# A change to a kernel

A Trainium2 kernel in raw Bass. Each change is traced through the code before it is run; then its result is given, and at the end why.

## The inputs

From the reference program:

~~~python
D_MODEL = 1024
BATCH = 1
SEQ = 256
DEPTH = 1
DEC_BATCH = 8
DEC_SEQ = 8
PAST_LEN = 1024
PAGE_SIZE = 128
GLA_HEADS = 4
GLA_DK = D_MODEL // 2 // GLA_HEADS
GLA_DV = D_MODEL // GLA_HEADS
GLA_LOWRANK = 16
GLA_GATE_NORM = 16.0
GLA_CHUNK = 16
MOBA_HEADS = 8
MOBA_HD = 64
MOBA_BLOCK = 256
MOBA_TOPK = 3
MOBA_QCHUNK = 16
ROPE_THETA = 10000.0
N_EXPERTS = 32
TOP_K = 4
D_FF = D_MODEL
SWIGLU_LIMIT = 7.0
SWIGLU_ALPHA = 1.702
MOE_BLOCK = 128
EPS = 1e-6
GLA_KW = GLA_HEADS * GLA_DK
GLA_VW = GLA_HEADS * GLA_DV
MOBA_W = MOBA_HEADS * MOBA_HD
IN_SPLITS = (GLA_KW, GLA_KW, GLA_VW, GLA_VW, GLA_LOWRANK, MOBA_W, MOBA_W, MOBA_W, D_MODEL, D_MODEL)
IN_WIDTH = 2 * GLA_KW + 2 * GLA_VW + GLA_LOWRANK + 3 * MOBA_W + 2 * D_MODEL
kernel_name = 'hybrid_gla_moba_moe_decode_step'
_drawn_inputs = setup_inputs
def setup_inputs(seed: int = 0) -> dict:
    key = jax.random.key(seed)
    ks = jax.random.split(key, 32)
    n_pages = PAST_LEN // PAGE_SIZE
    n_used = DEC_BATCH * n_pages
    n_pool = n_used + (n_used + 3) // 4
    def nrm(k, shape, scale):
        return jax.random.normal(k, shape, jnp.float32) * scale
    D = D_MODEL
    return {
        'x_prompt': nrm(ks[0], (BATCH, SEQ, D), 1.0),
        'x_sample': nrm(ks[1], (DEC_BATCH, DEC_SEQ, D), 1.0),
        'cache_k': nrm(ks[2], (DEPTH, n_pool, PAGE_SIZE, MOBA_HEADS, MOBA_HD), 1.0),
        'cache_v': nrm(ks[3], (DEPTH, n_pool, PAGE_SIZE, MOBA_HEADS, MOBA_HD), 1.0),
        'state_gla': nrm(ks[4], (DEPTH, DEC_BATCH, GLA_HEADS, GLA_DK, GLA_DV), 1.0),
        'page_table': jax.random.permutation(ks[5], n_pool)[:n_used].reshape(DEC_BATCH, n_pages).astype(jnp.int32),
        'c_prompt': nrm(ks[6], (BATCH, D), 1.0),
        'c_sample': nrm(ks[7], (DEC_BATCH, D), 1.0),
        'w_ada': nrm(ks[8], (DEPTH, D, 6 * D), D ** -0.5),
        'b_ada': nrm(ks[9], (DEPTH, 6 * D), 0.01),
        'g_norm1': 1.0 + nrm(ks[10], (DEPTH, D), 0.02),
        'w_in': nrm(ks[11], (DEPTH, D, IN_WIDTH), D ** -0.5),
        'w_gla_a2': nrm(ks[12], (DEPTH, GLA_LOWRANK, GLA_KW), GLA_LOWRANK ** -0.5),
        'b_gla_a2': nrm(ks[13], (DEPTH, GLA_KW), 0.1),
        'g_gla_head': 1.0 + nrm(ks[14], (DEPTH, GLA_DV), 0.02),
        'w_proj_gla': nrm(ks[15], (DEPTH, GLA_VW, D), GLA_VW ** -0.5),
        'w_proj_moba': nrm(ks[16], (DEPTH, MOBA_W, D), MOBA_W ** -0.5),
        'w_out': nrm(ks[17], (DEPTH, D, D), D ** -0.5),
        'g_norm2': 1.0 + nrm(ks[18], (DEPTH, D), 0.02),
        'w_router': nrm(ks[19], (DEPTH, D, N_EXPERTS), D ** -0.5),
        'b_router': nrm(ks[20], (DEPTH, N_EXPERTS), 0.01),
        'w_gate_up': nrm(ks[21], (DEPTH, N_EXPERTS, D, 2 * D_FF), D ** -0.5),
        'b_gate_up': nrm(ks[22], (DEPTH, N_EXPERTS, 2 * D_FF), 0.01),
        'w_down': nrm(ks[23], (DEPTH, N_EXPERTS, D_FF, D), D_FF ** -0.5),
        'b_down': nrm(ks[24], (DEPTH, N_EXPERTS, D), 0.01),
        'g_final': 1.0 + nrm(ks[25], (D,), 0.02),
    }
def setup_inputs(seed=0):
    import zlib
    import numpy as np
    out = dict(_drawn_inputs(seed))
    spreads = {}
    factors = {'g_norm1': 2.721,
     'g_gla_head': 3.607,
     'b_gate_up': 38.225,
     'b_down': 55.177,
     'g_final': 7.639,
     'g_norm2': 3.526,
     'b_router': 6.247}
    for name, (base, spread) in spreads.items():
        noise = np.random.default_rng([zlib.crc32(name.encode()), seed]).standard_normal(out[name].shape)
        drawn = base * np.exp(spread * noise) if base else spread * noise
        out[name] = __import__('jax').numpy.asarray(drawn.astype(out[name].dtype))
    for name, factor in factors.items():
        out[name] = (out[name] * factor).astype(out[name].dtype)
    return out
~~~

## The kernel

This version passes the check below. Parts that the changes do not touch are left out, as marked.

~~~python
from contextlib import ExitStack
import concourse.bass as bass
from concourse import mybir
F32 = mybir.dt.float32
I32 = mybir.dt.int32
U32 = mybir.dt.uint32
ACT = mybir.ActivationFunctionType
ALU = mybir.AluOpType
AX = mybir.AxisListType.X
P = 128
D = 1024
KD = D // P
NP_TOK, NB, LS = 256, 8, 8
NS_TOK = NB * LS
T = NP_TOK + NS_TOK
TILES = ((0, 128), (128, 128), (256, 64))
GH, DK, DV = 4, 128, 256
CH = 16
MH, HD = 8, 64
PAIRS = MH // 2
PAGE, NPAGES = 128, 8
BLOCK = 256
NBLK = PAGE * NPAGES // BLOCK
NEG = -1e30
GATE_NORM = 16.0
LEVELS = (16, 32, 64)
CLAMP = 38.0 * GATE_NORM
EPS = 1e-6
NE, TOPK = 32, 4
BT = 64
NX = 19
NCOL = 52
FREE = 4096
TAIL = (2, 0, 1)
LIMIT, ALPHA = 7.0, 1.702
C_GQ, C_GK, C_GV, C_GR, C_GA = 0, 512, 1024, 2048, 3072
C_MQ, C_MK, C_MV, C_BA, C_BB = 3088, 3600, 4112, 4624, 5648
SLOT = 4096
RING = 6
PRE = 4
NMEM = 28248
V_BADA, V_G1, V_G2, V_GF, V_BA2, V_GH = 0, 48, 56, 64, 72, 76
NVEC = 78
CST = {}
# ... lines 45 to 50 left out
NCST = _at
# ... lines 52 to 87 left out
    def __init__(self, engine, sem):
        self.engine, self.sem, self.fixed, self.local, self.loop, self.per = engine, sem, 0, 0, None, 0
    def link(self, ins):
        ins.then_inc(self.sem, 1)
        self.local += 1
        done = self.fixed + self.local
        self.engine.wait_ge(self.sem, done if self.loop is None else self.loop * self.per + done)
    def enter(self, loop, per):
        self.fixed, self.local, self.loop, self.per = self.fixed + self.local, 0, loop, per
    def leave(self, times):
        assert self.local == self.per, (self.local, self.per)
        self.fixed, self.local, self.loop = self.fixed + times * self.per, 0, None
def decoder_layer(nc, x_prompt, x_sample, cache_k, cache_v, state_gla, page_table, c_prompt, c_sample,
# ... lines 101 to 103 left out
    with ExitStack() as ctx:
        def sb(name, shape, dt=F32):
            return ctx.enter_context(nc.sbuf_tensor(name, shape, dt))
        def sem(name):
            return ctx.enter_context(nc.semaphore(name))
        h2_rows = nc.dram_tensor("h2_rows", [T, D], F32, kind="Internal").ap()
        y_rows = nc.dram_tensor("y_rows", [T * TOPK * 2, D // 2], F32, kind="Internal").ap()
        ring = sb("ring", [P, RING, SLOT])
        mem = sb("mem", [P, NMEM])
        late = ring[:, PRE:RING, :].rearrange("p a b -> p (a b)")
        def part(base, at, *dims):
            n = 1
            for d in dims:
                n *= d
            v = base[:, at:at + n]
            if len(dims) == 2:
                v = v.rearrange("p (a b) -> p a b", b=dims[1])
            if len(dims) == 3:
                v = v.rearrange("p (a b c) -> p a b c", b=dims[1], c=dims[2])
            return v
        cst = mem[:, 0:NCST]
        def const(name):
            a, n = CST[name]
            return mem[:, a:a + n]
# ... lines 128 to 145 left out
        o_tok = part(mem, g0 + 1024, D)
# ... lines 147 to 174 left out
        colA = part(mem, small + 72, 16)
        colB = part(mem, small + 88, 16)
        colC = part(mem, small + 104, 16)
        colD = part(mem, small + 120, 16)
        eps = part(mem, small + 136, 1)
# ... lines 180 to 194 left out
        tmp = part(late, 7840, 320)
# ... lines 196 to 199 left out
        bias = [part(mem, m0, 3072), part(mem, m0 + 3072, 3072)]
# ... lines 201 to 247 left out
        ps = ctx.enter_context(nc.psum_tensor("ps", [P, 8, 512], F32))
# ... lines 249 to 252 left out
        dve_step, act_step, eps_sb = sem("dve_step"), sem("act_step"), sem("eps_sb")
# ... lines 254 to 261 left out
        o_sq, o_norm, ot_ps, ot_sb = (sem(n) for n in ("o_sq", "o_norm", "ot_ps", "ot_sb"))
# ... lines 263 to 283 left out
        N_ADA = [[0, 1, 2, 3], [7, 9, 11, 13], [15, 17, 19, 20]]
        N_GQ, N_GK, N_TM, N_GR = 4, 5, (6, 8, 10, 12, 14), (16, 18)
        N_S0, N_BA, N_CACHE, N_PROJ = 21, 23, 27, 43
        N_PRE = 48
# ... lines 288 to 319 left out
        def item(n):
            return ring[:, n % PRE, :].rearrange("p (a b) -> p a b", b=512)
        def wait_item(eng, n):
            eng.wait_ge(land[n % PRE], landed[n])
# ... lines 324 to 327 left out
        def _(sp):
# ... lines 329 to 371 left out
            for half in range(2):
                sp.wait_ge(s_new, 2 * GH + 8 * GH)
                n = N_S0 + half
                sp.dma_start(gla_sample[0, 4 * half:4 * half + 4].rearrange("b h k v -> k (b h) v"),
                             ring[:, n % PRE, :].rearrange("p (b n) -> p b n", n=DV)).then_inc(s0_used, 16)
                sp.wait_ge(s0_used, 16 * (half + 1))
            for n in range(N_S0 + PRE, N_CACHE):
                load(n)
            sp.wait_ge(pt_in, 16)
            def key_pages(b, par):
                n = N_CACHE + 2 * par
                for j in range(NPAGES):
                    page = sp.value_load(ptab[0:1, bass.ds(b * NPAGES + j, 1)], min_val=0, max_val=cache_k.shape[1] - 1)
                    sp.dma_start(item(n)[:, j, :], k_pages[bass.ds(page, 1)].rearrange("o s n -> s (o n)")).then_inc(land[n % PRE], 16)
# ... lines 386 to 396 left out
            def expert_slot(e, s):
                if s < PRE:
                    sp.dma_start(ring[:, s, :].rearrange("p (k n) -> p k n", k=2),
                                 w_gate_up[0, bass.ds(e, 1), 2 * P * s:2 * P * (s + 1), :].rearrange("o (k p) n -> p (o k) n", p=P)).then_inc(land[s], 16)
                else:
                    k = s - PRE
                    sp.dma_start(ring[:, s, :].rearrange("p (k n) -> p k n", k=4),
                                 w_down[0, bass.ds(e, 1), 4 * P * k:4 * P * (k + 1), :].rearrange("o (k p) n -> p (o k) n", p=P)).then_inc(land[s], 16)
            def expert_bias(e, par):
                sp.dma_start(bias[par][0:1, 0:2 * D], b_gate_up[0, bass.ds(e, 1), :]).then_inc(b_land[par], 16)
                sp.dma_start(bias[par][0:1, 2 * D:3 * D], b_down[0, bass.ds(e, 1), :]).then_inc(b_land[par], 16)
            for s in range(PRE):
                sp.wait_ge(*used[N_PRE - PRE + s])
# ... lines 410 to 422 left out
            def expert_loads(e):
                for s in range(RING):
                    sp.wait_ge(slot_used, e * RING + (s + 1 - RING))
                    expert_slot(e, s)
# ... lines 427 to 460 left out
        def _(pe):
            mm = nc.tensor.matmul
            def tr(out, in_, n=P):
                return nc.tensor.transpose(out, in_, ident[0:n, 0:n])
# ... lines 465 to 482 left out
            def ada(g, q):
                if q == 0 and g:
                    pe.wait_ge(mod_done, g)
                elif q == 0:
                    pe.wait_ge(cT_sb, 1)
                wait_item(pe, N_ADA[g][q])
                w = ring[:, N_ADA[g][q] % PRE, :].rearrange("p (k n) -> p k n", k=2)
                for k in range(2):
                    for j in range(4):
                        last = mm(ps[32 * j:32 * j + 32, 6, :], scT[:, 2 * q + k, :], w[:, k, 512 * j:512 * j + 512],
                                  start=q == 0 and k == 0, stop=q == 3 and k == 1)
                last.then_inc(ada_ps, 1)
            def ada_rows(g):
                pe.wait_ge(mod_rows, g + 1)
                for c in range(4):
                    last = tr(ps[:, 7, c * P:(c + 1) * P], mod_sb[:, c * P:(c + 1) * P])
                last.then_inc(modT_ps, 1)
# ... lines 500 to 502 left out
            def fm_free(n):
                if n >= 3:
                    pe.wait_ge(fm_sb, n - 2)
                    if 13 <= n - 3 < 21:
                        pe.wait_ge(gr_sb, n - 15)
            def fm(n, w, M=P):
                fm_free(n)
                for k in range(KD):
                    if n == 0:
                        pe.wait_ge(h_done, k + 1)
                    last = mm(ps[0:M, n % 3, 0:T], w[:, k, :], hT[:, k, :], start=k == 0, stop=k == KD - 1)
                last.then_inc(fm_ps, 1)
            def fm_item(n0, it):
                wait_item(pe, it)
                for m in range(4):
                    fm(n0 + m, item(it)[:, :, m * P:(m + 1) * P])
# ... lines 519 to 527 left out
            for c in range(5):
                wait_item(pe, N_TM[c])
                for t, (t0, n) in enumerate(TILES):
# ... lines 531 to 539 left out
                    last.then_inc(tm_ps, 1)
                    if c == 4 and t == 0:
                        ada_rows(1)
                if c < 4:
# ... lines 544 to 566 left out
            def att_scores(u):
                t, h = divmod(u, GH)
                cols = slice(t * P, (t + 1) * P)
                if u:
                    pe.wait_ge(att_sb, u)
                for j, (kk, qq) in enumerate(((ekT, eqT), (elT, e0T), (k32, q32), (k64, q64))):
                    last = mm(ps[:, 4, j * P:(j + 1) * P], kk[:, h, cols], qq[:, h, cols], start=True, stop=True)
                last.then_inc(att_ps, 1)
            def o_and_delta(u):
                t, h = divmod(u, GH)
                values = v_tok[:, t, h * DV:(h + 1) * DV]
                pe.wait_ge(att_sb, u + 1)
                if u >= 2:
                    pe.wait_ge(o_norm, u - 1)
                if t:
                    pe.wait_ge(s_new, h + 1)
                    pe.wait_ge(q128_sb, 1)
                    mm(ps[:, 5 + u % 2, 0:DV], q128[:, h, P:2 * P], state[:, h, :], start=True, stop=False)
                mm(ps[:, 5 + u % 2, 0:DV], att[:, u % 2, :], values, start=t == 0, stop=True).then_inc(o_part, 1)
                pe.wait_ge(kt_sb, 1)
                if u >= 2:
                    pe.wait_ge(s_new, u - 1)
                mm(ps[:, u % 2, 0:DV], k_tok[:, t, h * DK:(h + 1) * DK], values, start=True, stop=True).then_inc(d_ps, 1)
            def o_transposes(t):
                n = TILES[t][1]
                pe.wait_ge(o_norm, GH * (t + 1))
                if t:
                    pe.wait_ge(ot_sb, t)
                for m in range(KD):
                    last = tr(ps[:, 7 if m < 4 else 2, (m % 4) * n:(m % 4 + 1) * n], o_tok[0:n, m * P:(m + 1) * P], n)
                last.then_inc(ot_ps, 1)
            att_scores(0)
# ... lines 599 to 605 left out
            for h in range(GH):
# ... lines 607 to 616 left out
                pe.wait_ge(qm_sb, h + 1)
                pe.wait_ge(o_norm, u - 1)
                values = v_tok[:, 2, h * DV:(h + 1) * DV]
                mm(ps[0:n, 5 + u % 2, 0:DV], att[:, u % 2, 0:n], values, start=True, stop=False)
                def delta(c):
                    pe.wait_ge(s_new, max(2 * GH, x0 + c - 2))
                    if h == 0 and c == 2:
                        pe.wait_ge(ot_sb, 2)
                    mm(ps[:, (8 * h + c) % 3, 0:DV], km[:, h % 2, c, :], values, start=True, stop=True).then_inc(d_ps, 1)
                delta(0)
                delta(1)
                for c in range(8):
                    prior = ring[:, (N_S0 + c // 4) % PRE, ((c % 4) * GH + h) * DV:((c % 4) * GH + h + 1) * DV]
                    mm(ps[0:n, 5 + u % 2, 0:DV], qm[:, h % 2, c, :], prior, start=False, stop=c == 7).then_inc(o_part, 1)
                    if c < 6:
                        delta(c + 2)
# ... lines 633 to 635 left out
            def gate_job(n):
                it, m = N_BA + (n - 29) // 4, (n - 29) % 4
                wait_item(pe, it)
                if n >= 31:
                    pe.wait_ge(fm_sb, n - 1)
                for k in range(KD):
                    last = mm(ps[:, n % 2, 0:T], item(it)[:, k, m * P:(m + 1) * P], hT[:, k, :], start=k == 0, stop=k == KD - 1)
                last.then_inc(fm_ps, 1)
            def prompt_scores(h):
                p, q0 = h // 2, HD * (h % 2)
                if h >= 2:
                    pe.wait_ge(ms_max, h - 1)
                bank = 2 + h % 2
                mm(ps[:, bank, 0:128], mqT[q0:q0 + HD, p, 0:128], mkT[q0:q0 + HD, p, 0:128], start=True, stop=True)
                mm(ps[:, bank, 128:384], mqT[q0:q0 + HD, p, 128:256], mkT[q0:q0 + HD, p, 0:256], start=True, stop=True).then_inc(ms_ps, 1)
            def prompt_probs(h):
                pe.wait_ge(ms_exp, h + 1)
                if h >= 2:
                    pe.wait_ge(mt_sb, h - 1)
                for j in range(3):
                    last = tr(ps[:, 4 + h % 2, j * P:(j + 1) * P], pexp[:, h % 2, j * P:(j + 1) * P])
                last.then_inc(mt_ps, 1)
            def prompt_values(h):
                pe.wait_ge(mt_sb, h + 1)
                if h >= 2:
                    pe.wait_ge(mo_sb, h - 1)
                bank, hs = 6 + h % 2, slice(h * HD, (h + 1) * HD)
                mm(ps[:, bank, 0:HD], ptp[:, h % 2, 0:P], mv_tok[:, 0, hs], start=True, stop=True)
                mm(ps[:, bank, HD:2 * HD], ptp[:, h % 2, P:2 * P], mv_tok[:, 0, hs], start=True, stop=False)
                mm(ps[:, bank, HD:2 * HD], ptp[:, h % 2, 2 * P:3 * P], mv_tok[:, 1, hs], start=False, stop=True).then_inc(mo_ps, 1)
# ... lines 666 to 680 left out
            def probs_copied(n):
                pe.wait_ge(cp_a, n)
                pe.wait_ge(cp_d, n)
            def cache_keys(b, half, par):
                nk = N_CACHE + 2 * par
                pe.wait_ge(land[nk % PRE], half * (16 * NPAGES) + landed[nk])
                for jj in range(2 * PAIRS):
                    p, f = divmod(jj, 2)
                    if jj >= 4:
                        pe.wait_ge(kt2_sb, b * 8 + jj - 3)
                    for q in range(4):
                        last = tr(ps[:, jj % 4, q * P:(q + 1) * P], item(nk)[:, 4 * f + q, p * P:(p + 1) * P])
                    last.then_inc(kt2_ps, 1)
            def cache_scores(b):
                pe.wait_ge(kt2_sb, b * 8 + 8)
                pe.wait_ge(q_sb, b + 1)
                for f in range(2):
                    for p in range(PAIRS):
                        mm(ps[32 * p:32 * p + 32, 4 + f, :], qs[:, p, :], kTs[:, p, 512 * f:512 * f + 512], start=True, stop=True)
                for p in range(PAIRS):
                    last = mm(ps[32 * p:32 * p + 32, 6, 0:NS_TOK], qs[:, p, :], mkT[:, p, NP_TOK:T], start=True, stop=True)
                last.then_inc(cs_ps, 1)
            def cache_probs(b, keys_before):
                pe.wait_ge(kt2_sb, keys_before)
                pe.wait_ge(cs_exp, b + 1)
                for j in range(NPAGES):
                    last = tr(ps[:, j // 4, (j % 4) * P:(j % 4 + 1) * P], pex[:, j * P:(j + 1) * P])
                last = tr(ps[0:NS_TOK, 2, 0:P], pex[:, PAGE * NPAGES:])
                last.then_inc(cp_ps, 1)
            def cache_values(b, half, par):
                nv = N_CACHE + 2 * par + 1
                pe.wait_ge(v_land[par], (half + 1) * (16 * NPAGES))
                for j in range(NPAGES + 1):
                    for p in range(PAIRS):
                        if j < NPAGES:
                            last = mm(ps[32 * p:32 * p + 32, 7, 0:P], pts[:, j, 32 * p:32 * p + 32], item(nv)[:, j, p * P:(p + 1) * P],
                                      start=j == 0, stop=False)
                        else:
                            last = mm(ps[32 * p:32 * p + 32, 7, 0:P], pto[:, 32 * p:32 * p + 32],
                                      mv_tok[:, 2, p * P:(p + 1) * P], start=False, stop=True)
                last.then_inc(co_ps, 1)
            def cache_out(b):
                pe.wait_ge(co_sb, b + 1)
                tr(ps[:, 7, 0:P], osm).then_inc(cot_ps, 1)
            def square_sum(k):
                pe.wait_ge(sq2_sb, k + 1)
                last = mm(ps[:, 4, 0:T], ones, sq[:, k, :], start=k == 0, stop=k == KD - 1)
                if k == KD - 1:
                    last.then_inc(ss2_ps, 1)
# ... lines 730 to 749 left out
            def cache_turn(b, half, par):
                cache_scores(b)
                probs_copied(b)
                cache_keys(b + 1, half + par, 1 - par)
                pe.wait_ge(cot_sb, b)
                cache_values(b - 1, half + par - 1, 1 - par)
                cache_probs(b, b * 8 + 15)
                cache_out(b - 1)
# ... lines 758 to 823 left out
            def xe_transposes(par, n, gathered):
                pe.wait_ge(x_land[par], gathered)
                pe.sem_inc(turns, 1)
                for k in range(KD):
                    last = tr(ps[:, par, k * BT:(k + 1) * BT], x_in[par][0:BT, k * P:(k + 1) * P], BT)
                last.then_inc(xe_ps, 1)
            def gate_up_bias(par, biases):
                pe.wait_ge(b_land[par], biases)
                for q in range(4):
                    out = ps[64 * (q % 2):64 * (q % 2) + 64, 2 + 2 * (q // 2) + par, :]
                    mm(out, const("row0"), bias[par][:, 512 * q:512 * q + 512], start=True, stop=False)
            def gate_up(par, n, weights):
                pe.wait_ge(xe_sb, n + 1)
                for s in range(PRE):
                    pe.wait_ge(land[s], weights + land0[s])
                    w = ring[:, s, :].rearrange("p (k n) -> p k n", k=2)
                    for k in range(2):
                        for q in range(4):
                            out = ps[64 * (q % 2):64 * (q % 2) + 64, 2 + 2 * (q // 2) + par, :]
                            last = mm(out, xeT[par][:, 2 * s + k, :], w[:, k, 512 * q:512 * q + 512], start=False, stop=s == 3 and k == 1)
                    last.then_inc(slot_used, 1)
            def down(par, n, weights):
# ... lines 846 to 849 left out
                for f in range(2):
                    mm(ps[64 * f:64 * f + 64, 7, :], const("row0"), bias[par][:, 2048 + 512 * f:2560 + 512 * f], start=True, stop=False)
                pe.wait_ge(at_sb, n + 1)
                for s in range(2):
                    pe.wait_ge(land[PRE + s], weights)
                    w = ring[:, PRE + s, :].rearrange("p (k n) -> p k n", k=4)
                    for k in range(4):
                        for f in range(2):
                            last = mm(ps[64 * f:64 * f + 64, 7, :], actT[:, k, s, :], w[:, k, 512 * f:512 * f + 512], start=False, stop=s == 1 and k == 3)
                    last.then_inc(slot_used, 1)
            pe.wait_ge(ix_done, 1)
# ... lines 861 to 880 left out
        def _(act):
            a = nc.scalar
            act.wait_ge(c_in, 32)
            a.activation(cexp[0:9, :], craw[0:9, :], ACT.Exp, scale=-1.0).then_inc(c_exp, 1)
            for k in range(KD):
                act.wait_ge(xT_ps, k + 1)
# ... lines 887 to 889 left out
            act.wait_ge(ss_ps, 1)
            a.activation(rstd, ps[:, 5, 0:T], ACT.Sqrt, scale=1.0 / D, bias=eps).then_inc(rms_sb, 1)
            def shifted(shift, before):
                for k in range(KD):
                    act.wait_ge(hp_sb, before + k + 1)
                    a.activation(hT[:, k, 0:NP_TOK], hT[:, k, 0:NP_TOK], ACT.Identity, bias=modT[:, shift, k, 0:1]).then_inc(h_done, 1)
            shifted(0, 0)
            for n in range(13):
                act.wait_ge(fm_ps, n + 1)
                bank = ps[:, n % 3, 0:T]
                if n == 0:
                    a.copy(gaT[0:16, :], bank[0:16, :]).then_inc(fm_sb, 1)
                elif n < 5:
                    a.copy(gqT[:, n - 1, :], bank).then_inc(fm_sb, 1)
                elif n < 9:
                    a.copy(gkT[:, n - 5, :], bank).then_inc(fm_sb, 1)
                else:
                    h = n - 9
                    a.activation(elT[:, h, :], bank, ACT.Identity, bias=vT[:, V_BA2 + h:V_BA2 + h + 1]).then_inc(fm_sb, 1)
            act.wait_ge(gla_d, 1)
            a.activation(eqT, eqT, ACT.Exp).then_inc(act_step, 1)
            act.wait_ge(act_step, 1)
            a.activation(eqT, eqT, ACT.Ln, bias=1.0).then_inc(gla_a, 1)
            act.wait_ge(gla_d, 3)
            a.activation(ekT, eqT, ACT.Exp, scale=-1.0 / GATE_NORM).then_inc(act_step, 1)
            act.wait_ge(act_step, 2)
            a.activation(eqT, eqT, ACT.Exp, scale=1.0 / GATE_NORM).then_inc(act_step, 1)
            a.activation(e0T, bT, ACT.Exp, scale=1.0 / GATE_NORM).then_inc(gla_a, 1)
            act.wait_ge(gla_d, 4)
            a.activation(elT, elT, ACT.Exp, scale=1.0 / GATE_NORM).then_inc(gla_a, 1)
            for n in range(13, 21):
                act.wait_ge(fm_ps, n + 1)
                a.activation(grT[:, n - 13, :], ps[:, n % 3, 0:T], ACT.Sigmoid).then_inc(fm_sb, 1)
            for n in range(21, 29):
                act.wait_ge(fm_ps, n + 1)
                which, p = divmod(n - 21, 4)
                a.copy((mqT, mkT)[which][:, p, :], ps[:, n % 3, 0:T]).then_inc(fm_sb, 1)
            act.wait_ge(kt_ps, 1)
            a.copy(k_tok[:, 0, :], ps[:, 2, :])
            a.copy(k_tok[:, 1, :], ps[:, 7, :]).then_inc(kt_sb, 1)
            for t, (t0, n) in enumerate(TILES):
                for h in range(GH):
                    u = GH * t + h
                    act.wait_ge(o_part, u + 1 if t < 2 else 2 * GH + 8 * h + 8)
                    if u:
                        act.wait_ge(o_sq, u)
                        act.wait_ge(o_norm, u)
                    a.activation(tmp[0:n, 0:DV], ps[0:n, 5 + u % 2, 0:DV], ACT.Square, accum_out=colA[0:n, 0:1]).then_inc(act_step, 1)
                    act.wait_ge(act_step, 4 + u)
                    a.activation(colC[0:n, 0:1], colA[0:n, 0:1], ACT.Sqrt, scale=1.0 / DV, bias=eps[0:n]).then_inc(o_sq, 1)
            def gate(n):
                act.wait_ge(fm_ps, n + 1)
                m = n - 29
                a.activation((baT if m < 8 else bbT)[:, m % 8, :], ps[:, n % 2, 0:T], ACT.Sigmoid).then_inc(fm_sb, 1)
            for h in range(MH):
                gate(29 + 2 * h)
                act.wait_ge(ms_max, h + 1)
                if h >= 2:
                    act.wait_ge(mt_ps, h - 1)
                    act.wait_ge(mo_sb, h - 1)
                e = pexp[:, h % 2, :]
                x = pin[:, h % 2, :]
                for t, (c0, c1) in enumerate(((0, P), (P, 3 * P))):
                    last = a.activation(e[:, c0:c1], x[:, c0:c1], ACT.Exp, scale=HD ** -0.5, bias=colB[:, 2 * (h % 2) + t:2 * (h % 2) + t + 1],
                                        accum_out=colC[:, 2 * (h % 2) + t:2 * (h % 2) + t + 1])
                last.then_inc(ms_exp, 1)
                gate(30 + 2 * h)
                act.wait_ge(mt_ps, h + 1)
                if h >= 2:
                    act.wait_ge(mo_ps, h - 1)
                a.copy(ptp[:, h % 2, :], ps[:, 4 + h % 2, 0:384]).then_inc(mt_sb, 1)
            act.wait_ge(mot_ps, 1)
            for f in range(2):
                a.copy(oTm[:, 2 * f:2 * f + 2, 0:NP_TOK], ps[:, 4 + f, :].rearrange("p (a b) -> p a b", b=NP_TOK)).then_inc(mot_sb, 1)
            def cache_keys(b):
                for jj in range(8):
                    act.wait_ge(kt2_ps, b * 8 + jj + 1)
                    f = jj % 2
                    a.copy(kTs[:, jj // 2, 512 * f:512 * f + 512], ps[:, jj % 4, :]).then_inc(kt2_sb, 1)
            def cache_exp(b):
                act.wait_ge(cs_max, b + 1)
                for j in range(NBLK + 1):
                    c0, c1 = (BLOCK * j, BLOCK * (j + 1)) if j < NBLK else (PAGE * NPAGES, PAGE * NPAGES + NS_TOK)
                    src = ps[:, 4 + j // 2, (j % 2) * BLOCK:(j % 2 + 1) * BLOCK] if j < NBLK else tmp[:, 0:NS_TOK]
                    last = a.activation(pex[:, c0:c1], src, ACT.Exp, scale=HD ** -0.5, bias=colB[:, j:j + 1], accum_out=colC[:, j:j + 1])
                last.then_inc(cs_exp, 1)
                act.wait_ge(cp_ps, b + 1)
                a.copy(pts[:, 0:4, :], ps[:, 0, :].rearrange("p (a b) -> p a b", b=P))
                a.copy(pto[0:NS_TOK, :], ps[0:NS_TOK, 2, 0:P]).then_inc(cp_a, 1)
# ... lines 979 to 983 left out
            act.wait_ge(ss2_ps, 1)
            a.activation(rstd, ps[:, 4, 0:T], ACT.Sqrt, scale=1.0 / D, bias=eps).then_inc(rms_sb, 1)
            shifted(3, KD)
            act.wait_ge(lgf_ps, 1)
# ... lines 988 to 994 left out
            for t, (t0, n) in enumerate(TILES):
                last = a.activation(gates[0:n, t, :], top[0:n, t, 0:TOPK], ACT.Exp, bias=colD[0:n, t:t + 1], accum_out=gsum[0:n, t:t + 1])
            last.then_inc(g_exp, 1)
            for i in range(10):
# ... lines 999 to 1009 left out
            def expert(par, n):
                act.wait_ge(xe_ps, n + 1)
                a.copy(xeT[par], ps[:, par, :].rearrange("p (k n) -> p k n", n=BT)).then_inc(xe_sb, 1)
                act.wait_ge(glu_sb, n + 1)
                a.activation(sig, glu, ACT.Sigmoid, scale=ALPHA).then_inc(sig_sb, 1)
                act.wait_ge(at_ps, n + 1)
                a.copy(actT, ps[:, 6, :].rearrange("p (c f n) -> p c f n", c=4, f=2)).then_inc(at_sb, 1)
# ... lines 1017 to 1026 left out
            for t in TAIL:
                n = TILES[t][1]
                act.wait_ge(y_in[t], 16)
                for k in (range(TOPK) if t == 2 else (1,)):
                    yk = ring[0:n, t, D * k:D * (k + 1)]
                    a.activation(yk, yk, ACT.Copy, scale=gates[0:n, t, k:k + 1]).then_inc(y1_sb[t], 1)
            for t in (0, 2, 1):
                n = TILES[t][1]
                act.wait_ge(x3_sb[t], 1)
                a.activation(ring[0:n, 3 + t, 0:D], ysum[0:n, t, :], ACT.Square, accum_out=ssq[0:n, t:t + 1]).then_inc(rms3_sb[t], 1)
                act.wait_ge(rms3_sb[t], 1)
                a.activation(ssq[0:n, t:t + 1], ssq[0:n, t:t + 1], ACT.Sqrt, scale=1.0 / D, bias=eps[0:n]).then_inc(rms3_sb[t], 1)
            act.wait_ge(rinv_sb[2], 1)
            a.activation(ring[0:NS_TOK, 2, 0:D], ysum[0:NS_TOK, 2, :], ACT.Copy, scale=rinv[0:NS_TOK, 2:3]).then_inc(rms3_sb[2], 1)
        def combined(v, eng, link, t):
            n = TILES[t][1]
            eng.wait_ge(y_in[t], 16)
            eng.wait_ge(y1_sb[t], 1)
            y = ring[0:n, t, :].rearrange("p (k d) -> p k d", k=TOPK)
            acc = ysum[0:n, t, :]
            link(v.scalar_tensor_tensor(acc, y[:, 0, :], gates[0:n, t, 0:1], y[:, 1, :], ALU.mult, ALU.add))
            for k in range(2, TOPK):
                link(v.scalar_tensor_tensor(acc, y[:, k, :], gates[0:n, t, k:k + 1], acc, ALU.mult, ALU.add))
            link(v.tensor_tensor(acc, acc, gate_p[0:n, :], ALU.mult))
            v.tensor_tensor(acc, acc, x_res[0:n, t, :], ALU.add).then_inc(x3_sb[t], 1)
        def final_norm(v, t):
            n = TILES[t][1]
            v.scalar_tensor_tensor(ysum[0:n, t, :], ysum[0:n, t, :], rinv[0:n, t:t + 1], gfin[0:n, :], ALU.mult, ALU.mult).then_inc(out_sb[t], 1)
        @block.vector
        def _(dve):
            v = nc.vector
            st = Steps(dve, dve_step)
            link = st.link
            v.memset(eps, EPS).then_inc(eps_sb, 1)
            link(v.memset(scT, 0.0))
            dve.wait_ge(vecT_ps, 1)
            v.tensor_copy(vT, ps[:, 0, 0:NVEC]).then_inc(vecT_sb, 1)
            dve.wait_ge(c_exp, 1)
            link(v.tensor_scalar_add(cexp[0:9, :], cexp[0:9, :], 1.0))
            link(v.reciprocal(cexp[0:9, :], cexp[0:9, :]))
            v.tensor_tensor(craw[0:9, :], craw[0:9, :], cexp[0:9, :], ALU.mult).then_inc(c_silu, 1)
            for k in range(KD):
# ... lines 1069 to 1072 left out
            def inverse_rms(sm, n):
                dve.wait_ge(sm, n)
                link(v.reciprocal(rstd, rstd))
            inverse_rms(rms_sb, 1)
            def modulation(g):
                dve.wait_ge(ada_ps, 4 * g + 4)
                v.tensor_copy(mod_sb, ps[:, 6, :]).then_inc(mod_rows, 1)
                dve.wait_ge(modT_ps, g + 1)
                dve.wait_ge(vecT_sb, 1)
                for j in range(4):
                    src = ps[:, 7, :].rearrange("p (c r) -> p c r", c=4)[:, :, 32 * j:32 * j + 9]
                    add = vT[:, V_BADA + 16 * g + 4 * j:V_BADA + 16 * g + 4 * j + 4, None].to_broadcast([P, 4, 9])
                    last = v.tensor_tensor(modT[:, 2 * g + j // 2, 4 * (j % 2):4 * (j % 2) + 4, :], src, add, ALU.add)
                last.then_inc(mod_done, 1)
            def scale_gain(gain, scale):
                link(v.scalar_tensor_tensor(s1, modT[:, scale], 1.0, vT[:, gain:gain + KD, None].to_broadcast([P, KD, 9]), ALU.add, ALU.mult))
            def modulated(shift):
                hs = hT[:, :, NP_TOK:T].rearrange("p k (b l) -> p k b l", l=LS)
                link(v.tensor_tensor(hT[:, :, NP_TOK:T], xT[:, :, NP_TOK:T], rstd[:, None, NP_TOK:T].to_broadcast([P, KD, NS_TOK]), ALU.mult))
                link(v.tensor_tensor(hs, hs, s1[:, :, 1:9, None].to_broadcast([P, KD, NB, LS]), ALU.mult))
                v.tensor_tensor(hs, hs, modT[:, shift, :, 1:9, None].to_broadcast([P, KD, NB, LS]), ALU.add).then_inc(hs_done, 1)
                for k in range(KD):
                    v.scalar_tensor_tensor(hT[:, k, 0:NP_TOK], xT[:, k, 0:NP_TOK], s1[:, k, 0:1], rstd[:, 0:NP_TOK], ALU.mult, ALU.mult).then_inc(hp_sb, 1)
# ... lines 1096 to 1099 left out
            def chunks(x, which):
                if which == 0:
                    return x[:, :, 0:NP_TOK].rearrange("p h (c l) -> p h c l", l=CH)
                return x[:, :, NP_TOK:T].rearrange("p h (c l) -> p h c l", l=LS)
            def against(out, at):
                for w, ln in ((0, CH), (1, LS)):
                    b = chunks(bT, w)
                    ref = b[:, :, :, at(ln):at(ln) + 1]
                    for h in range(GH):
                        yield chunks(out, w)[:, h], b[:, h], ref[:, h].to_broadcast([P, b.shape[2], ln])
            def level(w, q, k, e, q2, k2):
                for src, dst, mine, other in ((q, q2, 1, 0), (k, k2, 0, 1)):
                    if dst is None:
                        continue
                    for h in range(GH):
                        x, y = (z[:, h, 0:NP_TOK].rearrange("p (c a l) -> p a c l", a=2, l=w) for z in (src, dst))
                        d = e[:, h, 0:NP_TOK // w].rearrange("p (c a) -> p a c", a=2)[:, other, :, None].to_broadcast([P, NP_TOK // w // 2, w])
                        v.tensor_tensor(y[:, mine], x[:, mine], d, ALU.mult)
                        last = v.tensor_copy(y[:, other], x[:, other])
                return last
# ... lines 1120 to 1161 left out
            for n in range(15):
# ... lines 1163 to 1179 left out
                if 2 <= c < 4:
# ... lines 1181 to 1183 left out
                    sin = const("sin")[0:rows, None, 32 * t:32 * t + 32].to_broadcast([rows, MH, 32])
                    s = tmp[0:rows, 0:256].rearrange("p (h d) -> p h d", d=32)
                    v.tensor_tensor(r[:, :, 0, :], x[:, :, 0, :], cos, ALU.mult)
                    v.tensor_tensor(r[:, :, 1, :], x[:, :, 1, :], cos, ALU.mult)
                    link(v.tensor_tensor(s, x[:, :, 1, :], sin, ALU.mult))
                    link(v.tensor_tensor(r[:, :, 0, :], r[:, :, 0, :], s, ALU.subtract))
                    link(v.tensor_tensor(s, x[:, :, 0, :], sin, ALU.mult))
                    v.tensor_tensor(r[:, :, 1, :], r[:, :, 1, :], s, ALU.add).then_inc(tm_sb, 1)
                    dve.wait_ge(tm_sb, n + 1)
                if n >= 6:
                    decay(n - 6)
                if n == 11:
                    modulation(1)
            for m in range(8):
                dve.wait_ge(fm_sb, 14 + m)
                v.tensor_tensor(grT[:, m, :], ps[:, (13 + m) % 3, 0:T], grT[:, m, :], ALU.mult).then_inc(gr_sb, 1)
            modulation(2)
            dve.wait_ge(fm_sb, 29)
            dve.wait_ge(k_out, 32)
            level(64, q64, None, e64, q128, None).then_inc(q128_sb, 1)
            def masked(u):
                dve.wait_ge(att_ps, u + 1)
                four = ps[:, 4, :]
                link(v.tensor_tensor(four, four, const("gla_p"), ALU.mult))
                if u >= 2:
                    dve.wait_ge(o_part, u - 1)
                v.tensor_reduce(att[:, u % 2, :], four.rearrange("p (j n) -> p n j", j=4), AX, ALU.add).then_inc(att_sb, 1)
            def new_state(u):
                t, h = divmod(u, GH)
                dve.wait_ge(d_ps, u + 1)
                if t == 0:
                    v.tensor_copy(state[:, h, :], ps[:, u % 2, 0:DV]).then_inc(s_new, 1)
                else:
                    dve.wait_ge(o_part, u + 1)
                    v.scalar_tensor_tensor(state[:, h, :], state[:, h, :], e128[:, h, t:t + 1], ps[:, u % 2, 0:DV], ALU.mult, ALU.add).then_inc(s_new, 1)
            def normed(u):
                t, h = divmod(u, GH)
                n = TILES[t][1]
                dve.wait_ge(o_sq, u + 1)
                link(v.reciprocal(colB[0:n, 0:1], colC[0:n, 0:1]))
                if t and h == 0:
                    dve.wait_ge(ot_ps, t)
                v.tensor_scalar(o_tok[0:n, h * DV:(h + 1) * DV], ps[0:n, 5 + u % 2, 0:DV], colB[0:n, 0:1], None, ALU.mult).then_inc(o_norm, 1)
            def gated(t):
                t0, n = TILES[t]
                dve.wait_ge(ot_ps, t + 1)
                for f in range(2):
                    for j in range(2):
                        src = ps[:, 2 if f else 7, 0:4 * n].rearrange("p (h j n) -> p j h n", j=2, n=n)[:, j]
                        gr = grT[:, 4 * f:4 * f + 4, t0:t0 + n].rearrange("p (h j) n -> p j h n", j=2)[:, j]
                        to = oTg[:, 4 * f:4 * f + 4, t0:t0 + n].rearrange("p (h j) n -> p j h n", j=2)[:, j]
                        last = v.scalar_tensor_tensor(to, src, vT[:, V_GH + j:V_GH + j + 1], gr, ALU.mult, ALU.mult)
                last.then_inc(ot_sb, 1)
            masked(0)
            dve.wait_ge(kt_ps, 1)
            link(v.memset(qm, 0.0))
            for u in range(2 * GH):
                if u + 1 < 2 * GH:
                    masked(u + 1)
                new_state(u)
                normed(u)
                if u == GH:
                    gated(0)
            def sample_masks(h):
                if h >= 2:
                    dve.wait_ge(o_part, 2 * GH + 8 * (h - 1))
                else:
                    dve.wait_ge(att_ps, 2 * GH)
                at = 5120 + 8 * NS_TOK * (h % 2)
                diag = late[:, at:at + 8 * NS_TOK].rearrange("p (c x) -> p c x", x=NS_TOK)
                for c in range(8):
                    last = v.tensor_copy(diag[:, c, LS * c:LS * c + LS], e0T[:, h, NP_TOK + LS * c:NP_TOK + LS * c + LS])
                last.then_inc(qm_sb, 1)
                v.tensor_tensor(km[0:NS_TOK, h % 2], ps[0:NS_TOK, 3, None, h * DK:(h + 1) * DK].to_broadcast([NS_TOK, 8, DK]),
                                const("rows_s")[0:NS_TOK, :, None].to_broadcast([NS_TOK, 8, DK]), ALU.mult).then_inc(km_sb, 1)
            n = NS_TOK
            for h in range(GH):
                u = 2 * GH + h
                x0 = 2 * GH + 8 * h
                if h < 2:
                    sample_masks(h)
                dve.wait_ge(att_ps, u + 1)
                v.tensor_tensor(att[0:n, u % 2, 0:n], ps[0:n, 4, 0:n], const("gla_s")[0:n, 0:n], ALU.mult).then_inc(att_sb, 1)
                if h == 0:
                    gated(1)
                for c in range(8):
                    dve.wait_ge(d_ps, x0 + c + 1)
                    dve.wait_ge(o_part, x0 + c + 1)
                    s0 = ring[:, (N_S0 + c // 4) % PRE, ((c % 4) * GH + h) * DV:((c % 4) * GH + h + 1) * DV]
                    v.scalar_tensor_tensor(s0, s0, edec[:, h, 16 + c:17 + c], ps[:, (8 * h + c) % 3, 0:DV], ALU.mult, ALU.add).then_inc(s_new, 1)
                if h + 2 < GH:
                    sample_masks(h + 2)
                normed(u)
            gated(2)
            dve.wait_ge(gs_out, 16)
            def prompt_out(h):
                dve.wait_ge(mo_ps, h + 1)
                link(v.reciprocal(colD[:, 2 * (h % 2):2 * (h % 2) + 2], colC[:, 2 * (h % 2):2 * (h % 2) + 2]))
                for t in range(2):
                    last = v.tensor_scalar(om_tok[:, t, h * HD:(h + 1) * HD], ps[:, 6 + h % 2, t * HD:(t + 1) * HD],
                                           colD[:, 2 * (h % 2) + t:2 * (h % 2) + t + 1], None, ALU.mult)
                last.then_inc(mo_sb, 1)
            for h in range(MH):
                dve.wait_ge(ms_ps, h + 1)
                if h >= 2:
                    dve.wait_ge(ms_exp, h - 1)
                x = pin[:, h % 2, :]
                link(v.tensor_tensor(x, ps[:, 2 + h % 2, 0:384], const("causal"), ALU.add))
                v.tensor_reduce(colA[:, 0:1], x[:, 0:P], AX, ALU.max)
                link(v.tensor_reduce(colA[:, 1:2], x[:, P:3 * P], AX, ALU.max))
                v.tensor_scalar(colB[:, 2 * (h % 2):2 * (h % 2) + 2], colA[:, 0:2], -HD ** -0.5, None, ALU.mult).then_inc(ms_max, 1)
                if h:
                    prompt_out(h - 1)
            prompt_out(MH - 1)
            dve.wait_ge(mot_sb, 2)
            v.memset(pto[NS_TOK:P, :], 0.0)
            link(v.memset(qs, 0.0))
            def queries(b):
                for hh in range(2):
                    rows = slice(64 * hh, 64 * hh + 64)
                    last = v.tensor_copy(qs[rows, :, 8 * hh:8 * hh + 8], mqT[rows, :, bass.ds(b * LS + NP_TOK, LS)])
                last.then_inc(q_sb, 1)
            def cache_max(b):
                dve.wait_ge(cs_ps, b + 1)
                sc = ps[:, 4:6, :].rearrange("p a (b c) -> p a b c", c=BLOCK)
                gsum4 = colA[:, 0:4]
                v.tensor_reduce(gsum4.rearrange("p (a b) -> p a b", b=2), sc, AX, ALU.add)
                v.tensor_reduce(colD[:, 0:4].rearrange("p (a b) -> p a b", b=2), sc, AX, ALU.max)
                link(v.tensor_tensor(tmp[:, 0:NS_TOK], ps[:, 6, 0:NS_TOK], const("own")[:, bass.ds(b * NS_TOK, NS_TOK)], ALU.add))
                v.tensor_reduce(colD[:, 4:5], tmp[:, 0:NS_TOK], AX, ALU.max)
                mine = gsum4[:, :, None].to_broadcast([P, 4, 4])
                other = gsum4[:, None, :].to_broadcast([P, 4, 4])
                w = tmp[:, 64:80].rearrange("p (a b) -> p a b", b=4)
                w2 = tmp[:, 80:96].rearrange("p (a b) -> p a b", b=4)
                tri = const("tri").rearrange("p (a b) -> p a b", b=4)
                v.tensor_tensor(w, other, mine, ALU.is_gt)
                link(v.tensor_tensor(w2, other, mine, ALU.is_equal))
                link(v.tensor_tensor(w2, w2, tri, ALU.mult))
                link(v.tensor_tensor(w, w, w2, ALU.add))
                link(v.tensor_reduce(colA[:, 4:8], w, AX, ALU.add))
                link(v.tensor_scalar(colA[:, 8:12], colA[:, 4:8], 3.0, NEG, ALU.is_ge, ALU.mult))
                link(v.tensor_tensor(colD[:, 0:4], colD[:, 0:4], colA[:, 8:12], ALU.add))
                link(v.tensor_reduce(colD[:, 5:6], colD[:, 0:5], AX, ALU.max))
                link(v.tensor_scalar(colB[:, 4:5], colD[:, 5:6], -HD ** -0.5, None, ALU.mult))
                v.tensor_scalar(colB[:, 0:4], colA[:, 8:12], colB[:, 4:5], None, ALU.add).then_inc(cs_max, 1)
            def cache_probs(b):
                dve.wait_ge(cs_exp, b + 1)
                link(v.tensor_reduce(colD[:, 8:9], colC[:, 0:5], AX, ALU.add))
                link(v.reciprocal(colD[:, 9:10], colD[:, 8:9]))
                dve.wait_ge(cp_ps, b + 1)
                v.tensor_copy(pts[:, 4:8, :], ps[:, 1, :].rearrange("p (a b) -> p a b", b=P)).then_inc(cp_d, 1)
            def cache_scale(b):
                dve.wait_ge(co_ps, b + 1)
                v.tensor_scalar(osm, ps[:, 7, 0:P], colD[:, 9:10], None, ALU.mult).then_inc(co_sb, 1)
            def cache_out(b):
                dve.wait_ge(cot_ps, b + 1)
                for hh in range(2):
                    rows = slice(64 * hh, 64 * hh + 64)
                    src = ps[rows, 7, 0:P].rearrange("p (a r) -> p a r", r=32)[:, :, 8 * hh:8 * hh + 8]
                    last = v.tensor_copy(oTm[rows, :, bass.ds(b * LS + NP_TOK, LS)], src)
                last.then_inc(cot_sb, 1)
            def projected(n):
# ... lines 1346 to 1353 left out
                else:
                    v.scalar_tensor_tensor(xT[:, m, 0:NP_TOK], bank[:, 0:NP_TOK], modT[:, 2, m, 0:1], xT[:, m, 0:NP_TOK], ALU.mult, ALU.add)
                    w = tmp[:, 0:NS_TOK].rearrange("p (b l) -> p b l", l=LS)
                    link(v.tensor_tensor(w, bank[:, NP_TOK:T].rearrange("p (b l) -> p b l", l=LS),
                                         modT[:, 2, m, 1:9, None].to_broadcast([P, NB, LS]), ALU.mult))
                    v.tensor_tensor(xT[:, m, NP_TOK:T], xT[:, m, NP_TOK:T], tmp[:, 0:NS_TOK], ALU.add).then_inc(pj_sb, 1)
                    dve.wait_ge(pj_sb, n + 1)
                    v.tensor_tensor(sq[:, m, :], xT[:, m, :], xT[:, m, :], ALU.mult).then_inc(sq2_sb, 1)
# ... lines 1362 to 1449 left out
            for t, (t0, n) in enumerate(TILES):
                last = v.reciprocal(gsum[0:n, t:t + 1], gsum[0:n, t:t + 1])
            link(last)
            for t, (t0, n) in enumerate(TILES):
# ... lines 1454 to 1480 left out
            def row_rms(t):
                dve.wait_ge(rms3_sb[t], 2)
                n = TILES[t][1]
                v.reciprocal(rinv[0:n, t:t + 1], ssq[0:n, t:t + 1]).then_inc(rinv_sb[t], 1)
                dve.wait_ge(rinv_sb[t], 1)
            combined(v, dve, st.link, 0)
# ... lines 1487 to 1493 left out
        def _(pool):
# ... lines 1495 to 1497 left out
            def value_pages(b, par):
                n = N_CACHE + 2 * par + 1
                for j in range(NPAGES):
                    page = pool.value_load(ptab[0:1, bass.ds(b * NPAGES + j, 1)], min_val=0, max_val=cache_k.shape[1] - 1)
                    pool.dma_start(item(n)[:, j, :], v_pages[bass.ds(page, 1)].rearrange("o s n -> s (o n)")).then_inc(v_land[par], 16)
# ... lines 1503 to 1512 left out
            for par in range(2):
                g.memset(bias[par], 0.0).then_inc(zero_sb, 1)
            for par in range(2):
                g.memset(x_in[par], 0.0).then_inc(zero_sb, 1)
# ... lines 1517 to 1519 left out
            def gather(par, col, turn):
                g.tensor_copy(tok_col[0:BT, par:par + 1], tok_ix[0:BT, bass.ds(col, 1)]).then_inc(ix_sb, 1)
                pool.wait_ge(ix_sb, turn)
                pool.sem_inc(turns, 1)
                pool.indirect_dma_start(out=x_in[par][0:BT, :], out_offset=None, in_=h2_rows,
                                        in_offset=bass.IndirectOffsetOnAxis(ap=tok_col[0:BT, par:par + 1], axis=0),
                                        bounds_check=T - 1, oob_is_err=False).then_inc(x_land[par], 16)
            def scatter(par, col, turn):
                g.tensor_copy(row_col[:, par:par + 1], row_ix[:, bass.ds(col, 1)]).then_inc(ix_sb, 1)
                pool.wait_ge(ix_sb, turn)
                pool.sem_inc(turns, 1)
                pool.indirect_dma_start(out=y_rows, out_offset=bass.IndirectOffsetOnAxis(ap=row_col[:, par:par + 1], axis=0),
                                        in_=y_out[par], in_offset=None, bounds_check=T * TOPK * 2 - 1, oob_is_err=False).then_inc(y_sent[par], 16)
# ... lines 1533 to 1572 left out
_INS = ['x_prompt', 'x_sample', 'cache_k', 'cache_v', 'state_gla', 'page_table', 'c_prompt', 'c_sample',
        'w_ada', 'b_ada', 'g_norm1', 'w_in', 'w_gla_a2', 'b_gla_a2', 'g_gla_head', 'w_proj_gla', 'w_proj_moba',
        'w_out', 'g_norm2', 'w_router', 'b_router', 'w_gate_up', 'b_gate_up', 'w_down', 'b_down', 'g_final']
_OUTS = [(1, 256, 1024), (8, 8, 1024), (1, 1, 256, 8, 64), (1, 1, 256, 8, 64), (1, 1, 4, 128, 256),
         (1, 8, 8, 8, 64), (1, 8, 8, 8, 64), (1, 8, 4, 128, 256)]
def kernel(**inputs):
    import numpy as np
    import concourse.bacc as bacc
    from concourse.bass_utils import run_bass_kernel_spmd
    nc = bacc.Bacc("TRN2", target_bir_lowering=False, num_devices=1)
    arrays = {f"in_{name}": np.ascontiguousarray(inputs[name]) for name in _INS}
    arrays["in_consts"] = constants()
    args = [nc.dram_tensor(n, a.shape, mybir.dt.from_np(a.dtype), kind="ExternalInput").ap() for n, a in arrays.items()]
    args += [nc.dram_tensor(f"out_{i}", shape, F32, kind="ExternalOutput").ap() for i, shape in enumerate(_OUTS)]
    decoder_layer(nc, *args)
    r = run_bass_kernel_spmd(nc, [arrays], core_ids=[0])
    return tuple(r.results[0][f"out_{i}"] for i in range(len(_OUTS)))
~~~

## The check

Each version is built for the chip and then run in the instruction-level simulator with its race detector on. The run must end, and the outputs must be finite and agree with the reference within bounds. A version can fail by a data race, a semaphore race, a deadlock, NaN or inf, wrong values, a read of memory that it has not written, or a refusal by the build. The simulator fills memory that was never written with NaN and refuses most reads of bytes that still belong to an earlier tile.

## Change 1, to the kernel above

~~~diff
--- before.py
+++ after.py
@@ -931,12 +931,11 @@
                 for h in range(GH):
                     u = GH * t + h
                     act.wait_ge(o_part, u + 1 if t < 2 else 2 * GH + 8 * h + 8)
-                    if u:
-                        act.wait_ge(o_sq, u)
-                        act.wait_ge(o_norm, u)
-                    a.activation(tmp[0:n, 0:DV], ps[0:n, 5 + u % 2, 0:DV], ACT.Square, accum_out=colA[0:n, 0:1]).then_inc(act_step, 1)
+                    if u >= 2:
+                        act.wait_ge(o_norm, u - 1)
+                    a.activation(tmp[0:n, 0:DV], ps[0:n, 5 + u % 2, 0:DV], ACT.Square, accum_out=colA[0:n, u % 2:u % 2 + 1]).then_inc(act_step, 1)
                     act.wait_ge(act_step, 4 + u)
-                    a.activation(colC[0:n, 0:1], colA[0:n, 0:1], ACT.Sqrt, scale=1.0 / DV, bias=eps[0:n]).then_inc(o_sq, 1)
+                    a.activation(colC[0:n, u % 2:u % 2 + 1], colA[0:n, u % 2:u % 2 + 1], ACT.Sqrt, scale=1.0 / DV, bias=eps[0:n]).then_inc(o_sq, 1)
             def gate(n):
                 act.wait_ge(fm_ps, n + 1)
                 m = n - 29
@@ -1220,10 +1219,12 @@
                 t, h = divmod(u, GH)
                 n = TILES[t][1]
                 dve.wait_ge(o_sq, u + 1)
-                link(v.reciprocal(colB[0:n, 0:1], colC[0:n, 0:1]))
+                if u >= 2:
+                    dve.wait_ge(o_norm, u - 1)
+                link(v.reciprocal(colB[0:n, u % 2:u % 2 + 1], colC[0:n, u % 2:u % 2 + 1]))
                 if t and h == 0:
                     dve.wait_ge(ot_ps, t)
-                v.tensor_scalar(o_tok[0:n, h * DV:(h + 1) * DV], ps[0:n, 5 + u % 2, 0:DV], colB[0:n, 0:1], None, ALU.mult).then_inc(o_norm, 1)
+                v.tensor_scalar(o_tok[0:n, h * DV:(h + 1) * DV], ps[0:n, 5 + u % 2, 0:DV], colB[0:n, u % 2:u % 2 + 1], None, ALU.mult).then_inc(o_norm, 1)
             def gated(t):
                 t0, n = TILES[t]
                 dve.wait_ge(ot_ps, t + 1)
@@ -1241,9 +1242,11 @@
                 if u + 1 < 2 * GH:
                     masked(u + 1)
                 new_state(u)
-                normed(u)
+                if u:
+                    normed(u - 1)
                 if u == GH:
                     gated(0)
+            normed(2 * GH - 1)
             def sample_masks(h):
                 if h >= 2:
                     dve.wait_ge(o_part, 2 * GH + 8 * (h - 1))
@@ -1267,13 +1270,15 @@
                 if h == 0:
                     gated(1)
                 for c in range(8):
+                    if h and c == 2:
+                        normed(u - 1)
                     dve.wait_ge(d_ps, x0 + c + 1)
                     dve.wait_ge(o_part, x0 + c + 1)
                     s0 = ring[:, (N_S0 + c // 4) % PRE, ((c % 4) * GH + h) * DV:((c % 4) * GH + h + 1) * DV]
                     v.scalar_tensor_tensor(s0, s0, edec[:, h, 16 + c:17 + c], ps[:, (8 * h + c) % 3, 0:DV], ALU.mult, ALU.add).then_inc(s_new, 1)
                 if h + 2 < GH:
                     sample_masks(h + 2)
-                normed(u)
+            normed(3 * GH - 1)
             gated(2)
             dve.wait_ge(gs_out, 16)
             def prompt_out(h):
~~~

### Trace

1. Hunks in order.
 - ACT loop: at u >= 1, `act.wait_ge(o_sq, u)` and `act.wait_ge(o_norm, u)` go. For u >= 2, `act.wait_ge(o_norm, u - 1)` comes in. colA and colC use column u % 2 instead of 0.
 - `normed`: colB and colC use column u % 2, and a new `dve.wait_ge(o_norm, u - 1)` applies for u >= 2.
 - DVE main loop: `normed(u)` becomes `normed(u - 1)` for u >= 1, and `normed(7)` follows the loop.
 - DVE sample loop: `normed(u)` at the end of each head moves to c == 2 of the next head, and `normed(11)` runs before `gated(2)`.

2. ACT, tmp. Every Square writes tmp[0:n, 0:256]. With the o_sq wait gone, does Square(u+1) overlap Square(u)? `act.wait_ge(act_step, 4 + u)` follows each Square. The earlier increments are three (the first Exp, ekT, eqT), so Square(0) brings 4, Square(1) 5 and Square(11) 15. Each wait therefore needs its own Square to be complete. DVE's rotary use of tmp precedes masked(0), whose att_sb is behind o_part 1. The scratch has no overlapping writers.

3. colA. Square(0) writes column 0, Sqrt(0) reads it, Square(1) takes column 1, and Square(2) returns to column 0. Is Sqrt(0) finished by then? Square(2) waits o_norm >= 1, which comes from the tensor_scalar of normed(0), and that sits behind `dve.wait_ge(o_sq, 1)`, which is Sqrt(0)'s increment. At u = 11 the wait is o_norm >= 10, so normed(9), which saw o_sq 10. Ordered by the chain through DVE.

4. colC. Sqrt(2) overwrites column 0 while reciprocal(0) might still read it. o_norm 1 is incremented after `link` waited for reciprocal(0), and ACT has already waited on it before Square(2). Different columns serve adjacent units, so Sqrt(1) may run beside reciprocal(0) without touching its bytes.

5. colB. Reciprocal(2) writes column 0, which tensor_scalar(0) reads. The Trainium skill says that DVE's per-op drain does not make same-engine hazards safe for reading a result, so the semaphore matters. The added `dve.wait_ge(o_norm, u - 1)` gives o_norm >= 1 at u = 2 and >= 10 at u = 11, each being the tensor_scalar two units back. Tensor_scalar(u) reads after `link` has waited for the reciprocal. Both sides have a wait.

6. Legality and bounds. colA to colD have 16 columns each, so column 1 is inside. Rows 0:n are written before they are read: for t = 2, 64 rows are written and 64 read. Shapes remain [n, 1]. The new operands keep their memory kind and dtype.

7. PSUM banks 5 and 6. `normed(u - 1)` now runs later, so could PE overwrite its bank? o_and_delta(u+1) writes bank 5 + (u+1) % 2, the bank of u-1, after `pe.wait_ge(o_norm, u)`, which is normed(u-1). For u = 2 it waits 1, and for u = 7 it waits 6. In the sample part u = 8 waits 7 (normed(6)), u = 9 waits 8, and u = 11 waits 10 (normed(9)). ACT's Square on the same bank precedes normed through o_sq. While ACT reads the bank of u, DVE reads the bank of u-1, which is the other one. No two engines share a bank at once.

8. Main-loop progress, first trips. DVE u = 0: masked(1), new_state(0), no norm. u = 1: masked(2) needs att_ps 3 and o_part 1, new_state(1) needs d_ps 2, then normed(0) needs o_sq 1. PE o_and_delta(1) has no o_norm wait. o_and_delta(2) needs o_norm 1, which DVE reaches from att_scores(2) and o_and_delta(1), both earlier on PE if the scores lead by one. A middle trip, u = 5: masked(6), new_state(5), normed(4), where o_and_delta(6) needs o_norm 5. Last: u = 7 gives normed(6), then normed(7) gives o_norm 8. No cycle in these.

9. The transpose boundary. o_transposes(0) waits o_norm >= 4. normed(3) now sits in trip u = 4, after masked(5) (att_ps 6) and new_state(4) (d_ps 5, o_part 5). If PE issued the transposes before att_scores(5) or o_and_delta(4), the two engines would wait on each other. PE's call site lies in left-out lines. The printed limits: o_and_delta(6) needs o_norm 5, so normed(4), which waits ot_ps 1, hence the transposes come before it. DVE's `if u == GH: gated(0)` pairs naturally with a call after o_and_delta(4). With that place, new_state(4) can finish, normed(3) brings o_norm to 4, the transposes run and gated(0) follows. No printed line shows a cycle, though the place stays unseen.

10. o_tok. normed(4) overwrites head 0 columns after `dve.wait_ge(ot_ps, 1)`; it now follows gated(0), which already waited for it. normed(8) waits ot_ps 2, as does gated(1) at h = 0. o_transposes(1) needs o_norm 8, available before any sample_masks. The rows for t are complete before each transpose: counts 4, 8 and 12.

11. Sample progress. At h = 1, c = 2 (x0 = 16) DVE runs normed(8) and needs o_sq 9. ACT u = 8 needs o_part 16 and o_norm 7, both already reached. PE h = 1 needs only o_norm 8 and s_new up to 16 for delta(2), so it is not held by normed(8). At h = 2, PE needs o_norm 9, given by that normed(8). DVE sample_masks(1) precedes c == 2, so qm_sb 2 arrives. At h = 3, c = 2, normed(10) needs o_sq 11; ACT needs o_part 32 and o_norm 9. After the loop normed(11) needs o_part 40 and o_norm 10. Every wait looks backward.

12. Removed ordering elsewhere. sample_masks(h+2) formerly ran just before normed(u) and still runs after the c loop, behind its own o_part wait of 8 + 8(h+1). s_new counts and the delta banks (8h+c) % 3 are unchanged. Bank 2 is written at h = 0, c = 2 only after ot_sb 2. The final o_transposes waits o_norm 12, after every s_new. Link totals are unchanged, so dve_step arithmetic holds.

13. Later users of the columns. The prompt-attention reduces write colA[0:2] after gated(2), which waits ot_ps 3, hence o_norm 12 and o_sq 12. The colB write is behind the same wait, and ACT's colC write is behind ms_max. Closed for column 1 too.

14. Weighing. Columns, banks and counts close on printed waits. The riskiest new access is reciprocal(u) overwriting colB column u % 2, closed by `dve.wait_ge(o_norm, u - 1)`. The remaining doubt is a deadlock if the unseen o_transposes(0) call comes before o_and_delta(4). The forecast is that the version passes.

Verdict before the run: it passes the check (chance of passing: 86 in 100).

### Result

The version passed the check.

## Why change 1 passed

A near version failed with a data race:

~~~text
RaceCondition: Single-core race (core 0)
WRITE(mem) without proper synchronization with prior op READ(mem) which is DVE instruction #228, but this WRITE is only synchronized with DVE instructions through #227.
Prior Instruction I-4055 : DVE TensorScalarPtr wait:S[dve_step]>=52 out=[dt.float32@mem_set+21497:[[28248, 128], [1, 256]]] in=[dt.float32@ps_set+2560:[[4096, 128], [1, 256]], dt.float32@mem_set+28145:[[28248, 128], [1, 1]]] op0=AluOpType.mult reverse0=False op1=AluOpType.bypass reverse1=False apply_transpose=False is_tensor_scalar_addr=False is_scalar_tensor_tensor=False is_tensor_tensor_scan=False negate_second_output=False  update:S[o_norm]++1
[cut]
~~~

From that version to this one:

~~~diff
--- before.py
+++ after.py
@@ -1220,8 +1220,10 @@
                 n = TILES[t][1]
                 dve.wait_ge(o_sq, u + 1)
-                link(v.reciprocal(colB[0:n, 0:1], colC[0:n, u % 2:u % 2 + 1]))
+                if u >= 2:
+                    dve.wait_ge(o_norm, u - 1)
+                link(v.reciprocal(colB[0:n, u % 2:u % 2 + 1], colC[0:n, u % 2:u % 2 + 1]))
                 if t and h == 0:
                     dve.wait_ge(ot_ps, t)
-                v.tensor_scalar(o_tok[0:n, h * DV:(h + 1) * DV], ps[0:n, 5 + u % 2, 0:DV], colB[0:n, 0:1], None, ALU.mult).then_inc(o_norm, 1)
+                v.tensor_scalar(o_tok[0:n, h * DV:(h + 1) * DV], ps[0:n, 5 + u % 2, 0:DV], colB[0:n, u % 2:u % 2 + 1], None, ALU.mult).then_inc(o_norm, 1)
             def gated(t):
                 t0, n = TILES[t]
~~~

The tightest place is the column of colB. Earlier, ACT's `act.wait_ge(o_norm, u)` meant that o_sq u + 1 implied that tensor_scalar(u-1) had finished. Now ACT waits only `o_norm, u - 1`, so through that wait o_sq u + 1 vouches for tensor_scalar(u-2) at most.

The near version kept colB column 0 for every unit. Its message names a TensorScalarPtr that reads mem_set+28145, shape [1, 1], and updates o_norm. That is DVE #228, and the later WRITE is synchronized only through #227. The writer is not printed; likely it is the next unit's reciprocal. The bank offset 2560 (2560 / 512 = bank 5) makes the reader an even unit.

Here `colB[0:n, u % 2:u % 2 + 1]` puts neighbours in different columns, so the nearest conflict is two units back. That one is covered by `dve.wait_ge(o_norm, u - 1)`, and already by the chain from ACT's wait through o_sq, so the alternation is what changed the outcome; the wait without it would not cover unit u-1. The message supplies the rule applied: a write needs synchronization with the prior read even on the same engine. colA and colC are closed by ACT's o_norm wait.

On a chip. No chip run of this version is shown, and a pass in the simulator leaves that open.

The trace in hindsight. The forecast was right. Step 5 decided it: two colB columns, with tensor_scalar(u-2) known complete. It credits the added DVE wait and does not notice that o_sq u + 1 already implies o_norm u - 1 through ACT.

Step 11 is false in "needs only o_norm 8 and s_new up to 16 for delta(2), so it is not held by normed(8)". PE at h = 1 also waits qm_sb 2, and delta(5) waits s_new 19, whose increment at c = 2 follows normed(8). It is held, without a cycle, since normed(8) needs o_sq 9, which rests on o_part 16.

Steps 8 and 9 rested on left-out PE call sites: the scores leading by one, and o_transposes(0) after o_and_delta(4). The pass settles in the simulator that no deadlock arises there.

To carry over. When a cross-engine wait is loosened from the previous unit to the one before it, check every one-column scratch that the wait also protected, including a same-engine write after read. Each needs two alternating columns, or a wait or an explicit drain that covers the previous unit.
